# A change to a kernel

A Trainium2 kernel in Tile. Each change is traced through the code before it is run; then its result is given, and at the end why.

## The reference

~~~python
import jax, jax.numpy as jnp
from jax import lax
import numpy as np
D_MODEL = 2048
BATCH = 1
SEQ = 128
DEPTH = 1
DEC_BATCH = 1
DEC_SEQ = 512
PAST_LEN = 128
GRID_W = 64
N_HEADS = 8
QK_NOPE_DIM = 128
ROPE_DIM = 64
V_DIM = 128
KV_RANK = 256
ATTN_W = N_HEADS * V_DIM
CONV_W = D_MODEL - ATTN_W
CONV_K = 3
Q_COLS = N_HEADS * (QK_NOPE_DIM + ROPE_DIM)
IN_COLS = Q_COLS + KV_RANK + ROPE_DIM + 3 * CONV_W
D_FF = -(-8 * D_MODEL // (3 * 256)) * 256
Q_BLOCK = 128
ROPE_THETA = 10000.0
EPS = 1e-6
kernel_name = "hybrid_mla_shortconv_diffusion_step"
def _rms_norm(x, g):
    xf = x.astype(jnp.float32)
    y = xf * lax.rsqrt(jnp.mean(xf * xf, axis=-1, keepdims=True) + EPS)
    return (y * g.astype(jnp.float32)).astype(x.dtype)
def _axial_rope(length):
    rows = length // GRID_W
    row = jnp.repeat(jnp.arange(rows, dtype=jnp.float32), GRID_W)
    col = jnp.tile(jnp.arange(GRID_W, dtype=jnp.float32), rows)
    n_freq = ROPE_DIM // 4
    inv = ROPE_THETA ** (-jnp.arange(n_freq, dtype=jnp.float32) / n_freq)
    ang = jnp.concatenate([row[:, None] * inv, col[:, None] * inv], axis=-1)
    return jnp.cos(ang), jnp.sin(ang)
def _apply_rope(x, cos, sin):
    xf = x.astype(jnp.float32)
    x1, x2 = xf[..., :ROPE_DIM // 2], xf[..., ROPE_DIM // 2:]
    return jnp.concatenate([x1 * cos - x2 * sin, x2 * cos + x1 * sin], axis=-1).astype(x.dtype)
def _decompress(ckv, w_uk, w_uv):
    return (jnp.einsum('blr,rhd->blhd', ckv, w_uk),
            jnp.einsum('blr,rhd->blhd', ckv, w_uv))
def _attention(q_nope, q_rope, k_nope, k_rope, v):
    b, lq, h, _ = q_nope.shape
    nb = lq // Q_BLOCK
    scale = (QK_NOPE_DIM + ROPE_DIM) ** -0.5
    qn = q_nope.reshape(b, nb, Q_BLOCK, h, QK_NOPE_DIM).transpose(1, 0, 2, 3, 4)
    qr = q_rope.reshape(b, nb, Q_BLOCK, h, ROPE_DIM).transpose(1, 0, 2, 3, 4)
    def block(args):
        qn_b, qr_b = args
        s = (jnp.einsum('bqhd,bkhd->bhqk', qn_b, k_nope)
             + jnp.einsum('bqhr,bkr->bhqk', qr_b, k_rope))
        p = jax.nn.softmax(s.astype(jnp.float32) * scale, axis=-1).astype(v.dtype)
        return jnp.einsum('bhqk,bkhd->bqhd', p, v)
    o = lax.map(block, (qn, qr))
    return o.transpose(1, 0, 2, 3, 4).reshape(b, lq, h * V_DIM)
def _short_conv(bg, cg, u, w):
    z = cg * u
    zp = jnp.pad(z, ((0, 0), (1, 1), (0, 0)))
    y = zp[:, :-2] * w[0] + zp[:, 1:-1] * w[1] + zp[:, 2:] * w[2]
    return bg * y
def _layer(x, mod, rope, ctx_ckv, ctx_kr, w_in, g_kv, w_uk, w_uv, w_conv,
           g_attn_out, g_conv_out, w_out, g_norm1, g_norm2, w_gate_up, w_down):
    b, l, _ = x.shape
    shift1, scale1, gate1, shift2, scale2, gate2 = jnp.split(mod, 6, axis=-1)
    h = _rms_norm(x, g_norm1) * (1 + scale1) + shift1
    proj = h @ w_in
    o1 = Q_COLS
    o2 = o1 + KV_RANK
    o3 = o2 + ROPE_DIM
    q, ckv, kr, bg, cg, u = jnp.split(proj, [o1, o2, o3, o3 + CONV_W, o3 + 2 * CONV_W], axis=-1)
    ckv = _rms_norm(ckv, g_kv)
    q = q.reshape(b, l, N_HEADS, QK_NOPE_DIM + ROPE_DIM)
    q_nope, q_rope = q[..., :QK_NOPE_DIM], q[..., QK_NOPE_DIM:]
    k_nope, v = _decompress(ckv, w_uk, w_uv)
    if rope is None:
        k_rope = kr
    else:
        cos, sin = rope
        q_rope = _apply_rope(q_rope, cos[None, :, None, :], sin[None, :, None, :])
        kr_lat = _apply_rope(kr, cos[None], sin[None])
        ck_nope, cv = _decompress(ctx_ckv, w_uk, w_uv)
        k_nope = jnp.concatenate([ck_nope, k_nope], axis=1)
        v = jnp.concatenate([cv, v], axis=1)
        k_rope = jnp.concatenate([ctx_kr, kr_lat], axis=1)
    attn = _attention(q_nope, q_rope, k_nope, k_rope, v)
    conv = _short_conv(bg, cg, u, w_conv)
    mixed = jnp.concatenate([_rms_norm(attn, g_attn_out), _rms_norm(conv, g_conv_out)], axis=-1) @ w_out
    x = x + gate1 * mixed
    h2 = _rms_norm(x, g_norm2) * (1 + scale2) + shift2
    gte, up = jnp.split(h2 @ w_gate_up, 2, axis=-1)
    x = x + gate2 * ((jax.nn.silu(gte) * up) @ w_down)
    return x, ckv, kr
def setup_inputs(seed: int = 0) -> dict:
    key = jax.random.key(seed)
    ks = jax.random.split(key, 24)
    f32 = jnp.float32
    def nrm(k, shape, s=1.0):
        return jax.random.normal(k, shape, f32) * s
    def gain(k, shape):
        return 1.0 + 0.05 * jax.random.normal(k, shape, f32)
    return {
        'x_prompt': nrm(ks[0], (BATCH, SEQ, D_MODEL)),
        'x_sample': nrm(ks[1], (DEC_BATCH, DEC_SEQ, D_MODEL)),
        'cache_ckv': nrm(ks[2], (DEC_BATCH, DEPTH, PAST_LEN, KV_RANK)),
        'cache_krope': nrm(ks[3], (DEC_BATCH, DEPTH, PAST_LEN, ROPE_DIM)),
        'c': nrm(ks[4], (DEC_BATCH, D_MODEL)),
        'c_ctx': nrm(ks[5], (D_MODEL,)),
        'w_ada': nrm(ks[6], (DEPTH, D_MODEL, 6 * D_MODEL), 0.5 * D_MODEL ** -0.5),
        'b_ada': nrm(ks[7], (DEPTH, 6 * D_MODEL), 0.02),
        'g_norm1': gain(ks[8], (DEPTH, D_MODEL)),
        'w_in': nrm(ks[9], (DEPTH, D_MODEL, IN_COLS), D_MODEL ** -0.5),
        'g_kv': gain(ks[10], (DEPTH, KV_RANK)),
        'w_uk': nrm(ks[11], (DEPTH, KV_RANK, N_HEADS, QK_NOPE_DIM), KV_RANK ** -0.5),
        'w_uv': nrm(ks[12], (DEPTH, KV_RANK, N_HEADS, V_DIM), KV_RANK ** -0.5),
        'w_conv': nrm(ks[13], (DEPTH, CONV_K, CONV_W), CONV_K ** -0.5),
        'g_attn_out': gain(ks[14], (DEPTH, ATTN_W)),
        'g_conv_out': gain(ks[15], (DEPTH, CONV_W)),
        'w_out': nrm(ks[16], (DEPTH, D_MODEL, D_MODEL), D_MODEL ** -0.5),
        'g_norm2': gain(ks[17], (DEPTH, D_MODEL)),
        'w_gate_up': nrm(ks[18], (DEPTH, D_MODEL, 2 * D_FF), D_MODEL ** -0.5),
        'w_down': nrm(ks[19], (DEPTH, D_FF, D_MODEL), D_FF ** -0.5),
        'g_final': gain(ks[20], (D_MODEL,)),
    }
def reference(x_prompt, x_sample, cache_ckv, cache_krope, c, c_ctx, w_ada, b_ada, g_norm1,
              w_in, g_kv, w_uk, w_uv, w_conv, g_attn_out, g_conv_out, w_out, g_norm2,
              w_gate_up, w_down, g_final):
    rope = _axial_rope(x_sample.shape[1])
    xp, xs = x_prompt, x_sample
    new_ckv, new_kr = [], []
    for l in range(DEPTH):
        mod_ctx = (jax.nn.silu(c_ctx) @ w_ada[l] + b_ada[l])[None, None, :]
        mod_lat = (jax.nn.silu(c) @ w_ada[l] + b_ada[l])[:, None, :]
        ws = (w_in[l], g_kv[l], w_uk[l], w_uv[l], w_conv[l], g_attn_out[l], g_conv_out[l],
              w_out[l], g_norm1[l], g_norm2[l], w_gate_up[l], w_down[l])
        xp, ckv_l, kr_l = _layer(xp, mod_ctx, None, None, None, *ws)
        new_ckv.append(ckv_l)
        new_kr.append(kr_l)
        xs, _, _ = _layer(xs, mod_lat, rope, cache_ckv[:, l], cache_krope[:, l], *ws)
    y_prompt = _rms_norm(xp, g_final)
    y_sample = _rms_norm(xs, g_final)
    new_ckv_arr = jnp.stack(new_ckv, axis=1)
    new_kr_arr = jnp.stack(new_kr, axis=1)
    return (y_prompt, y_sample, new_ckv_arr, new_kr_arr)
_drawn_inputs = setup_inputs
def setup_inputs(seed=0):
    import zlib
    import numpy as np
    out = dict(_drawn_inputs(seed))
    spreads = {}
    factors = {'cache_krope': 3.351, 'g_attn_out': 5.654, 'g_conv_out': 5.62, 'g_norm2': 4.099}
    for name, (base, spread) in spreads.items():
        noise = np.random.default_rng([zlib.crc32(name.encode()), seed]).standard_normal(out[name].shape)
        drawn = base * np.exp(spread * noise) if base else spread * noise
        out[name] = __import__('jax').numpy.asarray(drawn.astype(out[name].dtype))
    for name, factor in factors.items():
        out[name] = (out[name] * factor).astype(out[name].dtype)
    return out
~~~

## The kernel

This version passes the check below.

~~~python
from contextlib import ExitStack
import numpy as np
import concourse.bacc as bacc
import concourse.bass as bass
import concourse.tile as tile
from concourse import mybir
from concourse.bass_utils import run_bass_kernel_spmd
F32 = mybir.dt.float32
F32R = mybir.dt.float32r
AF = mybir.ActivationFunctionType
ALU = mybir.AluOpType
AX = mybir.AxisListType
P = 128
D = 2048
KT = D // P
NH = 8
NOPE = 128
ROPE = 64
KVR = 256
CW = 1024
DFF = 5632
NMID = DFF // P
CHUNK = 4
NCH = NMID // CHUNK
S = 512
C = 128
QK = NOPE + ROPE
SCALE = QK ** -0.5
EPS = 1e-6
GRID_W = 64
NR, NT = 54, 6
NEARLY = 8
GROUPS = [[0]] + [[k, k + 1] for k in range(1, 15, 2)] + [[15]]
RATES = (1.25, 0.0, 1.0, 1.0, 1.6)
LAG = 1
_OFF = {}
_n = 0
for _name, _w in (("bada", 2 * 96), ("g1", 2 * KT), ("g2", 2 * KT), ("gkv", 2),
                  ("gattn", 8), ("gconv", 8), ("gfin", KT), ("wconv", 24), ("ident", P),
                  ("ctx", 2 * P), ("ctxkr", P), ("sel", 4)):
    _OFF[_name] = (_n, _n + _w)
    _n += _w
NCONST = _n
def build(nc, a):
    with tile.TileContext(nc) as tc, ExitStack() as es:
        pool = es.enter_context(tc.tile_pool(name="sb", bufs=1))
        psum = es.enter_context(tc.tile_pool(name="ps", bufs=1, space=bass.MemoryType.PSUM))
        _emit(nc, tc, pool, psum, a)
class _Halves:
    def __init__(self, t0, t1):
        self.t = (t0, t1)
    def __getitem__(self, key):
        return self.t[key[1]][key[0], key[2]]
def _emit(nc, tc, pool, psum, a):
    V, A, T, G = nc.vector, nc.scalar, nc.tensor, nc.gpsimd
    def R(dtype=F32, shape=(P, 2, 320), name="r"):
        return pool.tile(list(shape), dtype, name=name, tag="R", bufs=NR)
    def T1(dtype=F32, shape=(P, 2, 320), name="t1"):
        return pool.tile(list(shape), dtype, name=name, tag="T1", bufs=NT)
    def T2(dtype=F32, shape=(P, 2, 320), name="t2"):
        return pool.tile(list(shape), dtype, name=name, tag="T2", bufs=NT)
    def tagged(tag, shape, bufs, dtype=F32):
        return pool.tile(list(shape), dtype, name=tag, tag=tag, bufs=bufs)
    def small(shape, name, bufs=2):
        return tagged(name, shape, bufs)
    def psA():
        return psum.tile([P, 2, 512], F32, name="psA", tag="psA", bufs=2)
    def psB():
        return psum.tile([P, 512], F32, name="psB", tag="psB", bufs=4)
    def sam(t):
        return t[:, :, 0:256]
    def pro(t):
        return t[:, :, 256:320]
    def row(t):
        return t[:, :, 0:320]
    def two(ap, n):
        return ap.rearrange("p (j n) -> p j n", j=2)
    PARTS = ((0, sam), (1, pro))
    def last_of(engine):
        return next(i for i in reversed(nc.cur_bb.bb.instructions) if i.engine == engine.engine)
    class after:
        def __init__(self, *ins):
            self.c = [tc.issue_after(i) for i in ins]
        def __enter__(self):
            for c in self.c:
                c.__enter__()
        def __exit__(self, *e):
            for c in self.c:
                c.__exit__(*e)
    def split(hi, lo, src):
        A.copy(hi, src)
        return V.tensor_tensor(lo, src, hi.bitcast(F32), op=ALU.subtract)
    def split_mul(hi, lo, src, s):
        A.mul(hi, src, s)
        V.scalar_tensor_tensor(lo, src, s, hi.bitcast(F32), op0=ALU.mult, op1=ALU.subtract)
    def load(src, shape):
        raw = tagged("wr", shape, 3)
        nc.sync.dma_start(raw, src)
        return raw
    def wsplit(raw):
        hi, lo = tagged("wh", raw.shape, 4, F32R), tagged("wl", raw.shape, 4, F32R)
        newest[V] = split(hi, lo, raw).ins
        background()
        return hi, lo
    def mm3(out, w, x, first, last, n=320, halves=(0, 1)):
        for i, (p, q) in enumerate(((0, 0), (0, 1), (1, 0))):
            for j in halves:
                newest[T] = T.matmul(out[:, j, 0:n], w[p], x[q][:, j, 0:n], start=first and i == 0, stop=last and i == 2).ins
    cc = pool.tile([P, KT, 2], F32, name="cc")
    nc.sync.dma_start(cc, a["cc"])
    const = pool.tile([P, NCONST], F32, name="const")
    def cst(name, *dims):
        lo, hi = _OFF[name]
        ap = const[:, lo:hi]
        if len(dims) == 2:
            ap = ap.rearrange("p (a b) -> p a b", a=dims[0])
        return ap
    ident = cst("ident")
    bada = cst("bada", 96, 2)
    ones = pool.tile([P, P], F32, name="ones")
    G.memset(ones, 1.0)
    eps = pool.tile([P, 1], F32, name="eps")
    G.memset(eps, EPS)
    sc = pool.tile([P, KT, 2], F32, name="sc")
    scp = R(F32, (P, KT, 32))
    G.memset(scp, 0.0)
    A.activation(sc, cc, AF.Silu)
    A.copy(scp[:, :, 0:2], sc)
    mod1 = pool.tile([P, KT, 2, 2], F32, name="mod1")
    mod2 = pool.tile([P, 64, 2], F32, name="mod2")
    def rstd(ssq, width, halves=(0, 1), out=None, wide=False):
        out = out or R()
        v, t = T2(), T1()
        pa = psA() if wide else None
        ps = {j: pa[:, j, 0:320] if wide else psB()[:, 0:320] for j in halves}
        for j in halves:
            T.matmul(ps[j], ones, ssq[:, j, :], start=True, stop=True)
        for j in halves:
            A.activation(t[:, j, :], ps[j], AF.Ln, bias=eps, scale=1.0 / width)
            V.tensor_scalar(v[:, j, :], ps[j], 1.0 / width, EPS, op0=ALU.mult, op1=ALU.add)
        hs = slice(halves[0], halves[-1] + 1)
        vv, tt, oo = v[:, hs, :], t[:, hs, :], out[:, hs, :]
        A.activation(oo, tt, AF.Exp, scale=-0.5)
        V.tensor_tensor(tt, oo, oo, op=ALU.mult)
        V.scalar_tensor_tensor(tt, tt, -0.5, vv, op0=ALU.mult, op1=ALU.mult)
        V.scalar_tensor_tensor(oo, tt, 1.5, oo, op0=ALU.add, op1=ALU.mult)
        return out
    def add_sq(acc, t, first, e=G):
        if first:
            A.activation(acc, t, AF.Square)
        else:
            q = T2()
            qv = q if len(t.shape) == 3 else q[:, 0, :]
            A.activation(qv, t, AF.Square)
            e.tensor_tensor(acc, acc, qv, op=ALU.add)
    def ada1(g):
        pb = psB()
        for q in range(4):
            w = load(a["ada1"][g, q], (P, 4, 256))
            for k in (0, 2):
                for j in range(4):
                    kk = k + j // 2
                    T.matmul(pb[32 * j:32 * j + 32, 0:P], scp[:, 4 * q + kk, :], w[:, kk, (j % 2) * P:(j % 2 + 1) * P],
                             start=q + k == 0, stop=q + k == 5)
        if g == 0:
            nc.sync.dma_start(const, a["const"])
        ev = small([P, 256], "ev", 1)
        A.copy(ev[:, 0:P], pb[:, 0:P])
        T.matmul(pb[:, 256:260], ev[:, 0:P], cst("sel"), start=True, stop=True)
        b = const[:, _OFF["bada"][0]:_OFF["bada"][0] + 64].rearrange("p (s k v) -> p k s v", s=2, v=2)[:, g]
        V.tensor_tensor(mod1[:, g], two(pb[:, 256:260], 2), b, op=ALU.add)
        V.scalar_tensor_tensor(mod1[:, g, 1], mod1[:, g, 1], 1.0, cst("g1", KT, 2)[:, g, :], op0=ALU.add, op1=ALU.mult)
    def ada2(b):
        acc = [tagged("acc", (P, 512), 2) for _ in range(2)]
        for q in range(8):
            w = tagged("aw", (P, 2, 512), 2)
            nc.sync.dma_start(w, a["ada2"][b, q])
            for kk in range(2):
                k = 2 * q + kk
                with after(newest[V]):
                    for v in range(2):
                        if k == 0:
                            V.tensor_scalar(acc[v], w[:, kk], sc[:, k, v:v + 1], None, op0=ALU.mult)
                        else:
                            V.scalar_tensor_tensor(acc[v], w[:, kk], sc[:, k, v:v + 1], acc[v],
                                                   op0=ALU.mult, op1=ALU.add)
                yield
        yield
        yield
        with after(newest[T]):
            pb = psB()
            for v in range(2):
                for j in range(4):
                    T.matmul(pb[32 * j:32 * j + 32, v * P:(v + 1) * P], ones[:, 0:32], acc[v][:, j * P:(j + 1) * P],
                             start=True, stop=True)
            ev = small([P, 256], "ev", 1)
            A.copy(ev, pb[:, 0:256])
        yield
        with after(newest[T]):
            for v in range(2):
                T.transpose(pb[:, 256 + v * P:256 + (v + 1) * P], ev[:, v * P:(v + 1) * P], ident)
            col = pb[:, 256:512].rearrange("p (v j x) -> p j v x", v=2, j=4)[:, :, :, 0]
            fs = slice(4 * b, 4 * b + 4)
            V.tensor_tensor(mod2[:, fs, :], col, bada[:, 32 + 4 * b:36 + 4 * b, :], op=ALU.add)
            if 8 <= b < 12:
                g = cst("g2", KT, 2)[:, 4 * (b - 8):4 * (b - 8) + 4, :]
                V.scalar_tensor_tensor(mod2[:, fs, :], mod2[:, fs, :], 1.0, g, op0=ALU.add, op1=ALU.mult)
    newest = {}
    def ada2_steps():
        prev = iter(())
        for b in (0, 1, 2, 3, 4, 8, 5, 9, 6, 10, 7, 11, 12, 13, 14, 15):
            gen = ada2(b)
            for _ in range(16):
                next(gen)
                next(prev, None)
                yield b
            prev = gen
        for _ in prev:
            yield b
    steps = ada2_steps()
    credit = [0.0, 0.0]
    def background(rate=None):
        credit[0] += credit[1]
        while credit[0] >= 1:
            credit[0] -= 1
            next(steps, None)
    def rest_of_background():
        for _ in steps:
            pass
    def modulate(xk, sh, sc_):
        hi, lo = R(F32R, (P, 2, 322)), R(F32R, (P, 2, 322))
        for v, f in PARTS:
            split_mul(f(hi), f(lo), f(xk), sc_[:, v:v + 1])
        split(hi[:, :, 320:322], lo[:, :, 320:322], sh.unsqueeze(2).broadcast_to([P, 2, 2]))
        return hi, lo
    def scaled(ps, r, out=None):
        t, c2 = out or T1(), small([P, 2], "c2", 4)
        if isinstance(ps, _Halves):
            for j in range(2):
                V.tensor_tensor(t[:, j, :], ps[:, j, 0:320], r[:, j, :], op=ALU.mult)
                V.tensor_copy(c2[:, j:j + 1], ps[:, j, 320:321])
        else:
            V.tensor_tensor(t, row(ps), r, op=ALU.mult)
            V.tensor_copy(c2, ps[:, :, 320])
        return t, c2
    def finish(ps, r, out=None):
        t, c2 = scaled(ps, r)
        o = R() if out is None else None
        for v, f in PARTS:
            A.activation(f(o) if out is None else out[v], f(t), AF.Identity, bias=c2[:, v:v + 1])
        return o
    hs = []
    part = [None] * NEARLY
    ssq = R()
    ada1(0)
    for gi, ks in enumerate(GROUPS):
        ws = {}
        for k in ks:
            x = T1()
            nc.sync.dma_start(x, a["x"][k])
            raw = tagged("aw", (P, NEARLY, P), 2)
            nc.sync.dma_start(raw, a["w_early"][k])
            hs.append(modulate(x, mod1[:, k, 0], mod1[:, k, 1]))
            add_sq(ssq, x, k == 0)
            for i in range(2):
                ws[k, i] = wsplit(raw[:, 4 * i:4 * i + 4, :])
        if gi + 1 < len(GROUPS):
            for k in GROUPS[gi + 1]:
                ada1(k)
        for m in range(NEARLY):
            ps = psA()
            for k in ks:
                mm3(ps, [t[:, m % 4, :] for t in ws[k, m // 4]], hs[k], k == ks[0], k == ks[-1], 322)
            if gi == 0:
                part[m] = R(F32, (P, 2, 322))
                V.tensor_copy(part[m], ps[:, :, 0:322])
            else:
                V.tensor_tensor(part[m], ps[:, :, 0:322], part[m], op=ALU.add)
    r1 = rstd(ssq, D)
    cos, sin = R(F32, (P, 2, 256)), R(F32, (P, 2, 256))
    nc.sync.dma_start(cos, a["rope"][0])
    nc.sync.dma_start(sin, a["rope"][1])
    def rope(p):
        o, t = R(), T2(F32, (P, 2, 256))
        V.tensor_tensor(sam(o), sam(p), cos, op=ALU.mult)
        for q in range(4):
            i, o_ = 32 * q, 32 * (q ^ 1)
            V.tensor_tensor(t[o_:o_ + 32], sam(p)[i:i + 32], sin[i:i + 32], op=ALU.mult)
        V.tensor_tensor(sam(o), sam(o), t, op=ALU.add)
        A.copy(pro(o), pro(p))
        return o
    ckv_h, ckv_l = [R(F32R, (P, 640)) for _ in range(2)], [R(F32R, (P, 640)) for _ in range(2)]
    ckvp = pool.tile([P, 2, C], F32, name="ckvp")
    kr_h, kr_l = R(F32R, (P, 640)), R(F32R, (P, 640))
    krp = [pool.tile([P, C], F32, name=f"krp{i}") for i in range(2)]
    qr, qn = [], []
    def early_ckv():
        ps = [finish(part[i], r1) for i in range(2)]
        q = R()
        add_sq(q, ps[0], True)
        add_sq(q, ps[1], False, V)
        rk = rstd(q, KVR)
        ctx = cst("ctx", 2, P)
        for i in range(2):
            n = T1()
            V.scalar_tensor_tensor(n, ps[i], cst("gkv")[:, i:i + 1], rk, op0=ALU.mult, op1=ALU.mult)
            split(ckv_h[i][:, 0:128], ckv_l[i][:, 0:128], ctx[:, i, :])
            split(two(ckv_h[i][:, 128:640], 256), two(ckv_l[i][:, 128:640], 256), sam(n))
            A.copy(two(ckvp[:, i, :], 64), pro(n))
        nc.scalar.dma_start(a["o_ckv"], ckvp)
    def early_kr():
        ko = rope(finish(part[2], r1))
        split(kr_h[:, 0:128], kr_l[:, 0:128], cst("ctxkr"))
        split(two(kr_h[:, 128:640], 256), two(kr_l[:, 128:640], 256), sam(ko))
        for i in range(2):
            G.memset(krp[i], 0.0)
            A.copy(two(krp[i][64 * i:64 * i + 64, :], 64), pro(ko)[64 * i:64 * i + 64])
        nc.scalar.dma_start(a["o_kr"], krp[0][0:64, :])
    def early_qr():
        qr.append(rope(finish(part[3 + len(qr)], r1)))
    def early_qn():
        qn.append(finish(part[7], r1))
    early = [early_ckv, early_kr, early_qr, early_qr, early_qr, early_qr, early_qn]
    def proj(w, xs, pieces=(0, 1), n=320):
        ps = psA()
        for i in pieces:
            raw = load(w[i], (P, 8, P))
            for kk in range(8):
                if kk % 4 == 0:
                    ws = wsplit(raw[:, kk:kk + 4, :])
                mm3(ps, [t[:, kk % 4, :] for t in ws], xs[8 * (i - pieces[0]) + kk], i == pieces[0] and kk == 0,
                    i == pieces[-1] and kk == 7, n)
        return ps
    def seq(t):
        return two(t[:, 0:S], 256), two(t[:, S:640], 64)
    credit[1] = RATES[0]
    wcv = cst("wconv", 8, 3)
    conv = []
    cssq = R()
    for c in range(8):
        z, y = T2(F32, (P, 640)), T2(F32, (P, 640))
        finish(proj(a["w_rest"][3 * c], hs, n=322), r1, seq(z))
        t, c2 = scaled(proj(a["w_rest"][3 * c + 1], hs, n=322), r1)
        for v, f in PARTS:
            V.scalar_tensor_tensor(seq(z)[v], f(t), c2[:, v:v + 1], seq(z)[v], op0=ALU.add, op1=ALU.mult)
        A.mul(y, z, wcv[:, c, 1:2])
        for lo, hi in ((0, S), (S, 640)):
            V.scalar_tensor_tensor(y[:, lo + 1:hi], z[:, lo:hi - 1], wcv[:, c, 0:1], y[:, lo + 1:hi],
                                   op0=ALU.mult, op1=ALU.add)
            V.scalar_tensor_tensor(y[:, lo:hi - 1], z[:, lo + 1:hi], wcv[:, c, 2:3], y[:, lo:hi - 1],
                                   op0=ALU.mult, op1=ALU.add)
        t, c2 = scaled(proj(a["w_rest"][3 * c + 2], hs, n=322), r1, R())
        for v, f in PARTS:
            V.scalar_tensor_tensor(f(t), f(t), c2[:, v:v + 1], seq(y)[v], op0=ALU.add, op1=ALU.mult)
        conv.append(t)
        if early:
            early.pop(0)()
        add_sq(cssq, t, c == 0)
    for h in range(1, NH):
        qn.append(finish(proj(a["w_rest"][23 + h], hs, n=322), r1))
    del hs
    def kv_pair(pr):
        raw = load(a["w_kv"][pr], (P, 2, 2, 256))
        uk, uv = wsplit(raw[:, 0]), wsplit(raw[:, 1])
        def keys(e):
            cs = slice(e * P, (e + 1) * P)
            ps = psA()
            for r in range(2):
                mm3(ps, [t[:, r, cs] for t in uk], (two(ckv_h[r], 320), two(ckv_l[r], 320)), r == 0, r == 1)
            kh, kl = R(F32R), R(F32R)
            split(kh, kl, row(ps))
            pb = psB()
            for r in range(2):
                T.matmul(pb[:, 0:C], raw[:, 0, r, cs], ckvp[:, r, :], start=r == 0, stop=r == 1)
            kp = small([P, C], "kp")
            A.copy(kp, pb[:, 0:C])
            return kh, kl, kp
        vh, vl = [R(F32R, (P, 5, P)) for _ in range(2)], [R(F32R, (P, 5, P)) for _ in range(2)]
        for t0 in (0, 2, 4):
            n = min(2, 5 - t0)
            pb = psB()
            pv = pb.rearrange("p (t e d) -> p t e d", t=2, e=2)
            for t in range(t0, t0 + n):
                out = pb[:, (t - t0) * 256:(t - t0 + 1) * 256]
                ts = slice(t * P, (t + 1) * P)
                for r in range(2):
                    T.matmul(out, ckv_h[r][:, ts], uv[0][:, r, :], start=r == 0, stop=False)
                    T.matmul(out, ckv_h[r][:, ts], uv[1][:, r, :], start=False, stop=False)
                    T.matmul(out, ckv_l[r][:, ts], uv[0][:, r, :], start=False, stop=r == 1)
            for e in range(2):
                split(vh[e][:, t0:t0 + n, :], vl[e][:, t0:t0 + n, :], pv[:, 0:n, e, :])
        pb = psB()
        for r in range(2):
            T.matmul(pb[:, 0:256], ckvp[:, r, :], raw[:, 1, r, :], start=r == 0, stop=r == 1)
        vp = small([P, 256], "vp")
        A.copy(vp, pb[:, 0:256])
        qp = small([P, C], "qrp")
        A.mul(two(qp, 64), pro(qr[pr]), SCALE)
        return keys, [(vh[e], vl[e], vp[:, e * P:(e + 1) * P]) for e in range(2)], qp
    def q_split(h):
        pr, e = h // 2, h % 2
        qh, ql, qs = R(F32R, (P, S)), R(F32R, (P, S)), R(F32R, (P, S))
        split_mul(two(qh, 256), two(ql, 256), sam(qn[h]), SCALE)
        a0, b0 = 64 * e, 64 * (1 - e)
        split_mul(two(qs[a0:a0 + 64, :], 256), two(qs[b0:b0 + 64, :], 256), sam(qr[pr])[a0:a0 + 64], SCALE)
        qp = small([P, C], "qnp")
        A.mul(two(qp, 64), pro(qn[h]), SCALE)
        return qh, ql, qs, qp
    anchor = []
    def softmax(s, p):
        nm, sm = small([P, 1], "nm", 4), small([P, 1], "sm", 4)
        i = V.tensor_reduce(nm, s, axis=AX.XY if len(s.shape) == 3 else AX.X, op=ALU.max, negate=True)
        anchor[:] = [A.activation(p, s, AF.Exp, bias=nm, accum_out=sm).ins, i.ins]
        V.reciprocal(sm, sm)
        V.tensor_scalar(p, p, sm, None, op0=ALU.mult)
    attn = []
    assq = R()
    def scores(h, k, q, qrp, j):
        kh, kl, kp = k
        qh, ql, qs, qnp = q
        out = []
        for t in (2 * j, 2 * j + 1):
            ts = slice(t * P, (t + 1) * P)
            ps = psA()
            for i, (st, mv) in enumerate(((qh, kh), (qh, kl), (ql, kh), (qs, two(kr_h, 320)), (qs, two(kr_l, 320)))):
                for i2 in range(2):
                    T.matmul(ps[:, i2, 0:320], st[:, ts], mv[:, i2, :], start=i == 0, stop=i == 4)
            p = T1()
            softmax(row(ps), p)
            out.append(p.rearrange("p a b -> p (a b)"))
        if j:
            pb = psB()
            T.matmul(pb[:, 0:C], qnp, kp, start=True, stop=False)
            T.matmul(pb[:, 0:C], qrp, krp[h % 2], start=False, stop=True)
            p = small([P, C], "pp")
            softmax(pb[:, 0:C], p)
            out.append(p)
        return out
    def values(h, v, j, p):
        vh, vl, vp = v
        if j == 0:
            attn.append(R())
        o = attn[h]
        po = psB()
        for k0 in (0, 2, 4):
            n = min(2, 5 - k0)
            pb = psB()
            for k in range(n):
                for t in range(2):
                    T.transpose(pb[:, k * 256 + t * P:k * 256 + (t + 1) * P], p[t][:, (k0 + k) * P:(k0 + k + 1) * P], ident)
            ph, pl = T2(F32R, (P, 2, 256)), T2(F32R, (P, 2, 256))
            split(ph[:, 0:n, :], pl[:, 0:n, :], two(pb, 256)[:, 0:n, :])
            for k in range(n):
                for i, (st, mv) in enumerate(((vh, ph), (vh, pl), (vl, ph))):
                    T.matmul(po[:, 0:256], st[:, k0 + k, :], mv[:, k, :], start=k0 + k == 0 and i == 0,
                             stop=k0 + k == 4 and i == 2)
        A.copy(o[:, j, 0:256], po[:, 0:256])
        if j:
            pb = psB()
            T.transpose(pb[:, 0:C], p[2], ident)
            pt = small([P, C], "pt")
            A.copy(pt, pb[:, 0:C])
            T.matmul(pb[:, 256:256 + C], vp, pt, start=True, stop=True)
            A.copy(pro(o), two(pb[:, 256:256 + C], 64))
            add_sq(assq, o, h == 0)
    def gains(ts, g):
        res = []
        for i, t in enumerate(ts):
            hl = R(F32R), R(F32R)
            split_mul(*hl, t, g[:, i:i + 1])
            res.append(hl)
        return res
    credit[1] = RATES[1]
    kv = kv_pair(0)
    k = kv[0](0)
    with after(last_of(A), last_of(V)):
        q = q_split(0)
    late = []
    todo = []
    for h in range(NH):
        for j in range(2):
            if len(todo) >= LAG:
                values(*todo.pop(0))
            p = scores(h, k, q, kv[2], j)
            todo.append((h, kv[1][h % 2], j, p))
            if h == 5 and j == 1:
                late = list(anchor)
            if j == 0 and h + 1 < NH:
                with after(*anchor):
                    kv2 = kv_pair(h // 2 + 1) if h % 2 else kv
                    k2, q2 = kv2[0]((h + 1) % 2), q_split(h + 1)
        if h + 1 < NH:
            kv, k, q = kv2, k2, q2
    while todo:
        values(*todo.pop(0))
    def add_gated(ps, r, m):
        t = T1()
        V.tensor_tensor(t, row(ps), r, op=ALU.mult)
        for v, f in PARTS:
            V.scalar_tensor_tensor(f(x1[m]), f(t), mod2[:, m, v:v + 1], f(x1[m]), op0=ALU.mult, op1=ALU.add)
    x1 = []
    credit[1] = RATES[2]
    with after(*late):
        rc = rstd(cssq, CW)
        ns = gains(conv, cst("gconv"))
        del conv
        for m in range(KT):
            ps = proj(a["w_out"][m], ns, (0,))
            x1.append(R())
            nc.sync.dma_start(x1[m], a["x"][m])
            add_gated(ps, rc, m)
    with after(last_of(A), last_of(V)):
        ns = gains(attn, cst("gattn"))
    del attn
    ra = rstd(assq, CW)
    ssq = R()
    hs = []
    ps2, raw2, ws2 = [], [], []
    def first_two(k):
        if k == 0:
            ps2.extend(_Halves(psB(), psB()) for _ in range(2))
        if k % 8 == 0:
            raw2[:] = [load(a["w_gu"][m, k // 8], (P, 8, P)) for m in range(2)]
        if k % 4 == 0:
            ws2[:] = [wsplit(t[:, k % 8:k % 8 + 4, :]) for t in raw2]
        for m in range(2):
            mm3(ps2[m], [w[:, k % 4, :] for w in ws2[m]], hs[k], k == 0, k == KT - 1, 322)
    credit[1] = RATES[3]
    for m in range(KT):
        add_gated(proj(a["w_out"][m], ns, (1,)), ra, m)
        add_sq(ssq, x1[m], m == 0, G if m < KT - 2 else V)
        hs.append(modulate(x1[m], mod2[:, 16 + m, :], mod2[:, 32 + m, :]))
        if m >= 8:
            first_two(m - 8)
    for k in range(8, KT):
        first_two(k)
    del ns
    r2 = rstd(ssq, D, wide=True)
    def gate(ps, r=None):
        s = R()
        if r is None:
            A.activation(s, row(ps), AF.Silu)
        else:
            t, c2 = scaled(ps, r)
            for v, f in PARTS:
                A.activation(f(s), f(t), AF.Silu, bias=c2[:, v:v + 1])
        return s
    def up(s, ps, r=None):
        if r is None:
            V.tensor_tensor(s, row(ps), s, op=ALU.mult)
        else:
            t, c2 = scaled(ps, r)
            for v, f in PARTS:
                V.scalar_tensor_tensor(f(s), f(t), c2[:, v:v + 1], f(s), op0=ALU.add, op1=ALU.mult)
        hl = T1(F32R), T2(F32R)
        split(*hl, s)
        return hl
    for k in range(KT):
        xr, h = T1(), T2()
        V.tensor_tensor(xr, x1[k], r2, op=ALU.mult)
        for v, f in PARTS:
            A.activation(f(h), f(xr), AF.Identity, bias=mod2[:, 16 + k, v:v + 1], scale=mod2[:, 32 + k, v:v + 1])
        hs[k] = R(F32R), R(F32R)
        split(*hs[k], h)
    credit[1] = RATES[4]
    mids = [up(gate(ps2[0], r2), ps2[1], r2)]
    del ps2
    def mid(m):
        s = gate(proj(a["w_gu"][2 * m], hs))
        return up(s, proj(a["w_gu"][2 * m + 1], hs))
    def add_down(ps, m, js):
        for v, cs in ((0, slice(0, 256)), (1, slice(256, 320))):
            V.scalar_tensor_tensor(x1[m][:, js, cs], ps[:, :, cs], mod2[:, 48 + m, v:v + 1], x1[m][:, js, cs],
                                   op0=ALU.mult, op1=ALU.add)
    def down(c, mids, mps):
        for mp in mps:
            raw = load(a["w_down"][c, mp], (P, 2, CHUNK, P))
            for e in range(2):
                ps = psA()
                ws = wsplit(raw[:, e])
                for kk in range(CHUNK):
                    mm3(ps, [t[:, kk, :] for t in ws], mids[kk], kk == 0, kk == CHUNK - 1)
                add_down(ps, 2 * mp + e, slice(0, 2))
    for c in range(NCH):
        if c > 0:
            mids = [mid(CHUNK * c)]
            rest_of_background()
            down(c - 1, prev, range(8))
        mids += [mid(CHUNK * c + i) for i in range(1, CHUNK)]
        prev = mids
    ws = []
    for mp in range(8):
        raw = load(a["w_down"][NCH - 1, mp], (P, 2, CHUNK, P))
        for e in range(2):
            hl = [t.rearrange("p a b -> p (a b)")[:, 0:512].rearrange("p (k m) -> p k m", m=P) for t in hs[2 * mp + e]]
            split(*hl, raw[:, e])
            ws.append(hl)
    fssq, rf = R(), R()
    def out_y(m, j):
        o = R(F32, (P, 320), "o")
        V.scalar_tensor_tensor(o, x1[m][:, j, :], cst("gfin")[:, m:m + 1], rf[:, j, :], op0=ALU.mult, op1=ALU.mult)
        nc.sync.dma_start(a["o_y"][m, j], o)
    for j in range(2):
        for m in range(KT):
            pb = psB().unsqueeze(1)
            for kk in range(CHUNK):
                for i, (p, q) in enumerate(((0, 0), (0, 1), (1, 0))):
                    T.matmul(pb[:, 0, 0:320], ws[m][p][:, kk, :], mids[kk][q][:, j, :],
                             start=kk + i == 0, stop=kk == CHUNK - 1 and i == 2)
            add_down(pb, m, slice(j, j + 1))
            add_sq(fssq[:, j, :], x1[m][:, j, :], m == 0, V)
            if j:
                out_y(m, 0)
        rstd(fssq, D, (j,), rf)
    for m in range(KT):
        out_y(m, 1)
def _cols(w, m):
    return np.ascontiguousarray(w.reshape(2, 8, P, m, P).transpose(3, 0, 2, 1, 4))
def _feat(v):
    return v.reshape(-1, P).T
def _select():
    s = np.zeros((P, 4), np.float32)
    for j in range(4):
        for v in range(2):
            s[32 * j + v, 2 * (j % 2) + v] = 1.0
    return s
def _tables():
    rows = S // GRID_W
    row = np.repeat(np.arange(rows, dtype=np.float32), GRID_W)
    col = np.tile(np.arange(GRID_W, dtype=np.float32), rows)
    nf = ROPE // 4
    inv = np.float32(10000.0) ** (-np.arange(nf, dtype=np.float32) / np.float32(nf))
    ang = np.concatenate([row[:, None] * inv, col[:, None] * inv], axis=-1).astype(np.float32)
    cos, sin = np.cos(ang).T, np.sin(ang).T
    return np.ascontiguousarray(np.stack([np.concatenate([cos] * 4), np.concatenate([sin, -sin] * 2)])
                                .reshape(2, P, 2, 256).astype(np.float32))
def _arrays(i):
    i = {k: np.asarray(v) for k, v in i.items()}
    d = {}
    xs, xp = i["x_sample"][0], i["x_prompt"][0]
    x = np.concatenate([xs[:256], xp[:64], xs[256:], xp[64:]])
    d["x"] = np.ascontiguousarray(x.T.reshape(KT, P, 2, 320))
    dup = lambda v: np.repeat(_feat(v)[:, :, None], 2, axis=2).reshape(P, -1)
    ctxT = i["cache_ckv"][0, 0].T
    krT = i["cache_krope"][0, 0].T
    d["const"] = np.ascontiguousarray(np.concatenate([
        dup(i["b_ada"][0]), dup(i["g_norm1"][0]), dup(i["g_norm2"][0]),
        _feat(i["g_kv"][0]), _feat(i["g_attn_out"][0]), _feat(i["g_conv_out"][0]), _feat(i["g_final"]),
        i["w_conv"][0].T.reshape(8, P, 3).transpose(1, 0, 2).reshape(P, -1),
        np.eye(P, dtype=np.float32),
        ctxT.reshape(2, P, P).transpose(1, 0, 2).reshape(P, -1),
        np.concatenate([krT, krT]),
        _select(),
    ], axis=1))
    d["cc"] = np.ascontiguousarray(np.stack([_feat(i["c"][0]), _feat(i["c_ctx"])], axis=2))
    wa = i["w_ada"][0]
    d["ada1"] = np.ascontiguousarray(wa[:, :2 * D].reshape(4, 4, P, 2, KT, P).transpose(4, 0, 2, 1, 3, 5)
                                     .reshape(KT, 4, P, 4, 256))
    d["ada2"] = np.ascontiguousarray(wa[:, 2 * D:].reshape(8, 2, P, 16, 512).transpose(3, 0, 2, 1, 4))
    w = i["w_in"][0]
    o1 = NH * QK
    o2 = o1 + KVR
    o3 = o2 + ROPE
    heads = w[:, :o1].reshape(D, NH, QK)
    kr = w[:, o2:o3]
    early = np.concatenate([w[:, o1:o2], kr, kr, heads[:, :, NOPE:].reshape(D, -1), heads[:, :NEARLY - 7, :NOPE].reshape(D, -1)], axis=1)
    d["w_early"] = np.ascontiguousarray(early.reshape(KT, P, NEARLY, P))
    bg, cg, u = (w[:, o3 + n * CW:o3 + (n + 1) * CW].reshape(D, 8, P) for n in range(3))
    trip = np.stack([u, cg, bg], axis=2).reshape(D, -1)
    d["w_rest"] = _cols(np.concatenate([trip, heads[:, NEARLY - 7:, :NOPE].reshape(D, -1)], axis=1), 39 - NEARLY)
    uk, uv = i["w_uk"][0].reshape(2, P, 4, 256), i["w_uv"][0].reshape(2, P, 4, 256)
    d["w_kv"] = np.ascontiguousarray(np.stack([uk, uv]).transpose(3, 2, 0, 1, 4))
    wo = i["w_out"][0]
    d["w_out"] = _cols(np.concatenate([wo[CW:], wo[:CW]]), KT)
    gu = i["w_gate_up"][0].reshape(D, 2, NMID, P).transpose(0, 2, 1, 3).reshape(D, -1)
    d["w_gu"] = _cols(gu, 2 * NMID)
    d["w_down"] = np.ascontiguousarray(i["w_down"][0].reshape(NCH, CHUNK, P, 8, 2, P).transpose(0, 3, 2, 4, 1, 5))
    d["rope"] = _tables()
    return d
_OUTS = {"o_y": (KT, 2, P, 320), "o_ckv": (P, 2, C), "o_kr": (ROPE, C)}
def kernel(**inputs):
    arrays = _arrays(inputs)
    nc = bacc.Bacc("TRN2", target_bir_lowering=False, num_devices=1, dynamic_dma_scratch_size=1024)
    aps = {n: nc.dram_tensor(n, v.shape, F32, kind="ExternalInput").ap() for n, v in arrays.items()}
    for n, s in _OUTS.items():
        aps[n] = nc.dram_tensor(n, s, F32, kind="ExternalOutput").ap()
    build(nc, aps)
    res = run_bass_kernel_spmd(nc, [arrays], core_ids=[0]).results[0]
    y = res["o_y"].transpose(0, 2, 1, 3).reshape(D, 2, 320)
    ys = np.ascontiguousarray(y[:, :, :256].reshape(D, S).T)[None]
    yp = np.ascontiguousarray(y[:, :, 256:].reshape(D, C).T)[None]
    ckv = np.ascontiguousarray(res["o_ckv"].transpose(2, 1, 0).reshape(C, KVR))[None, None]
    kr = np.ascontiguousarray(res["o_kr"].T)[None, None]
    return yp, ys, ckv, kr
~~~

## The check

Each version is built for the chip and then run in the instruction-level simulator with its race detector on. The run must end, and the outputs must be finite and agree with the reference within bounds. A version can fail by a data race, a semaphore race, a deadlock, NaN or inf, wrong values, a read of memory that it has not written, or a refusal by the build. The simulator fills memory that was never written with NaN and refuses most reads of bytes that still belong to an earlier tile. Tile gives a tile its slot at its first write; tiles of one tag take their slots in the order in which the code first writes them, while other ready work may be reordered; a deadlock over slots is found when the kernel is built. The race detector takes semaphore waits and drains, with what follows from them, as order. Queue order serves between TensorE's matmuls and transposes, except in the row-tile case below; on another engine it does not order a compute instruction's write after an earlier compute instruction's read, whatever the distance. It also counts as data races, when nothing orders them, two engines on one PSUM bank and 32-partition quadrant, reads included; two matmuls from different row tiles of one tiling mode into one bank and quadrant; and two Pool instructions in which different Q7 cores both read or both write the same 16 partitions, the cores being counted from each operand's start partition. A wait on an engine's compute instruction covers its earlier compute instructions. Most reads of SBUF or PSUM bytes last written under another tensor's name are refused, padding included.

## Change 1, to the kernel above

~~~diff
--- before.py
+++ after.py
@@ -31,7 +31,7 @@
 NR, NT = 54, 6
 NEARLY = 8
 GROUPS = [[0]] + [[k, k + 1] for k in range(1, 15, 2)] + [[15]]
-RATES = (1.25, 0.0, 1.0, 1.0, 1.6)
+RATES = (1.25, 0.0, 1.0, 0.6, 1.6)
 LAG = 1
 _OFF = {}
 _n = 0
@@ -42,7 +42,7 @@
     _n += _w
 NCONST = _n
 def build(nc, a):
-    with tile.TileContext(nc) as tc, ExitStack() as es:
+    with tile.TileContext(nc, schedule_with_timeline_sim=True) as tc, ExitStack() as es:
         pool = es.enter_context(tc.tile_pool(name="sb", bufs=1))
         psum = es.enter_context(tc.tile_pool(name="ps", bufs=1, space=bass.MemoryType.PSUM))
         _emit(nc, tc, pool, psum, a)
@@ -106,8 +106,12 @@
         for i, (p, q) in enumerate(((0, 0), (0, 1), (1, 0))):
             for j in halves:
                 newest[T] = T.matmul(out[:, j, 0:n], w[p], x[q][:, j, 0:n], start=first and i == 0, stop=last and i == 2).ins
+    def fetch(dst, src):
+        with after(newest[nc.sync]):
+            newest[nc.sync] = nc.sync.dma_start(dst, src).ins
+    newest = {}
     cc = pool.tile([P, KT, 2], F32, name="cc")
-    nc.sync.dma_start(cc, a["cc"])
+    newest[nc.sync] = nc.sync.dma_start(cc, a["cc"]).ins
     const = pool.tile([P, NCONST], F32, name="const")
     def cst(name, *dims):
         lo, hi = _OFF[name]
@@ -156,14 +160,20 @@
     def ada1(g):
         pb = psB()
         for q in range(4):
-            w = load(a["ada1"][g, q], (P, 4, 256))
-            for k in (0, 2):
+            if q % 2:
+                ws = [T2(F32, (P, 2, 256)) for _ in range(2)]
+                for i in range(2):
+                    fetch(ws[i], a["ada1"][g, q, :, 2 * i:2 * i + 2])
+            else:
+                w = tagged("wr", (P, 4, 256), 3)
+                fetch(w, a["ada1"][g, q])
+                ws = [w[:, 0:2], w[:, 2:4]]
+            for i in range(2):
                 for j in range(4):
-                    kk = k + j // 2
-                    T.matmul(pb[32 * j:32 * j + 32, 0:P], scp[:, 4 * q + kk, :], w[:, kk, (j % 2) * P:(j % 2 + 1) * P],
-                             start=q + k == 0, stop=q + k == 5)
+                    T.matmul(pb[32 * j:32 * j + 32, 0:P], scp[:, 4 * q + 2 * i + j // 2, :],
+                             ws[i][:, j // 2, (j % 2) * P:(j % 2 + 1) * P], start=q + i == 0, stop=q + i == 4)
         if g == 0:
-            nc.sync.dma_start(const, a["const"])
+            fetch(const, a["const"])
         ev = small([P, 256], "ev", 1)
         A.copy(ev[:, 0:P], pb[:, 0:P])
         T.matmul(pb[:, 256:260], ev[:, 0:P], cst("sel"), start=True, stop=True)
@@ -205,7 +215,6 @@
             if 8 <= b < 12:
                 g = cst("g2", KT, 2)[:, 4 * (b - 8):4 * (b - 8) + 4, :]
                 V.scalar_tensor_tensor(mod2[:, fs, :], mod2[:, fs, :], 1.0, g, op0=ALU.add, op1=ALU.mult)
-    newest = {}
     def ada2_steps():
         prev = iter(())
         for b in (0, 1, 2, 3, 4, 8, 5, 9, 6, 10, 7, 11, 12, 13, 14, 15):
@@ -257,9 +266,9 @@
         ws = {}
         for k in ks:
             x = T1()
-            nc.sync.dma_start(x, a["x"][k])
+            fetch(x, a["x"][k])
             raw = tagged("aw", (P, NEARLY, P), 2)
-            nc.sync.dma_start(raw, a["w_early"][k])
+            fetch(raw, a["w_early"][k])
             hs.append(modulate(x, mod1[:, k, 0], mod1[:, k, 1]))
             add_sq(ssq, x, k == 0)
             for i in range(2):
@@ -359,6 +368,7 @@
     for h in range(1, NH):
         qn.append(finish(proj(a["w_rest"][23 + h], hs, n=322), r1))
     del hs
+    rc = rstd(cssq, CW, out=cssq)
     def kv_pair(pr):
         raw = load(a["w_kv"][pr], (P, 2, 2, 256))
         uk, uv = wsplit(raw[:, 0]), wsplit(raw[:, 1])
@@ -479,11 +489,11 @@
     todo = []
     for h in range(NH):
         for j in range(2):
-            if len(todo) >= LAG:
-                values(*todo.pop(0))
             p = scores(h, k, q, kv[2], j)
             todo.append((h, kv[1][h % 2], j, p))
-            if h == 5 and j == 1:
+            if len(todo) > LAG:
+                values(*todo.pop(0))
+            if h == 5 and j == 0:
                 late = list(anchor)
             if j == 0 and h + 1 < NH:
                 with after(*anchor):
@@ -501,7 +511,6 @@
     x1 = []
     credit[1] = RATES[2]
     with after(*late):
-        rc = rstd(cssq, CW)
         ns = gains(conv, cst("gconv"))
         del conv
         for m in range(KT):
@@ -512,7 +521,7 @@
     with after(last_of(A), last_of(V)):
         ns = gains(attn, cst("gattn"))
     del attn
-    ra = rstd(assq, CW)
+    ra = rstd(assq, CW, out=assq)
     ssq = R()
     hs = []
     ps2, raw2, ws2 = [], [], []
@@ -555,23 +564,16 @@
         hl = T1(F32R), T2(F32R)
         split(*hl, s)
         return hl
-    for k in range(KT):
-        xr, h = T1(), T2()
-        V.tensor_tensor(xr, x1[k], r2, op=ALU.mult)
-        for v, f in PARTS:
-            A.activation(f(h), f(xr), AF.Identity, bias=mod2[:, 16 + k, v:v + 1], scale=mod2[:, 32 + k, v:v + 1])
-        hs[k] = R(F32R), R(F32R)
-        split(*hs[k], h)
     credit[1] = RATES[4]
     mids = [up(gate(ps2[0], r2), ps2[1], r2)]
     del ps2
-    def mid(m):
-        s = gate(proj(a["w_gu"][2 * m], hs))
-        return up(s, proj(a["w_gu"][2 * m + 1], hs))
-    def add_down(ps, m, js):
-        for v, cs in ((0, slice(0, 256)), (1, slice(256, 320))):
-            V.scalar_tensor_tensor(x1[m][:, js, cs], ps[:, :, cs], mod2[:, 48 + m, v:v + 1], x1[m][:, js, cs],
-                                   op0=ALU.mult, op1=ALU.add)
+    def mid(m, r=None):
+        n = 320 if r is None else 322
+        s = gate(proj(a["w_gu"][2 * m], hs, n=n), r)
+        return up(s, proj(a["w_gu"][2 * m + 1], hs, n=n), r)
+    def add_down(ps, m):
+        for v, f in PARTS:
+            V.scalar_tensor_tensor(f(x1[m]), f(ps), mod2[:, 48 + m, v:v + 1], f(x1[m]), op0=ALU.mult, op1=ALU.add)
     def down(c, mids, mps):
         for mp in mps:
             raw = load(a["w_down"][c, mp], (P, 2, CHUNK, P))
@@ -580,11 +582,21 @@
                 ws = wsplit(raw[:, e])
                 for kk in range(CHUNK):
                     mm3(ps, [t[:, kk, :] for t in ws], mids[kk], kk == 0, kk == CHUNK - 1)
-                add_down(ps, 2 * mp + e, slice(0, 2))
-    for c in range(NCH):
-        if c > 0:
+                add_down(ps, 2 * mp + e)
+    mids += [mid(i, r2) for i in range(1, CHUNK)]
+    prev, mids = mids, [mid(CHUNK, r2)]
+    rest_of_background()
+    down(0, prev, range(8))
+    for k in range(KT):
+        xr, h = T1(), T2()
+        V.tensor_tensor(xr, x1[k], r2, op=ALU.mult)
+        for v, f in PARTS:
+            A.activation(f(h), f(xr), AF.Identity, bias=mod2[:, 16 + k, v:v + 1], scale=mod2[:, 32 + k, v:v + 1])
+        hs[k] = R(F32R), R(F32R)
+        split(*hs[k], h)
+    for c in range(1, NCH):
+        if c > 1:
             mids = [mid(CHUNK * c)]
-            rest_of_background()
             down(c - 1, prev, range(8))
         mids += [mid(CHUNK * c + i) for i in range(1, CHUNK)]
         prev = mids
@@ -595,25 +607,60 @@
             hl = [t.rearrange("p a b -> p (a b)")[:, 0:512].rearrange("p (k m) -> p k m", m=P) for t in hs[2 * mp + e]]
             split(*hl, raw[:, e])
             ws.append(hl)
-    fssq, rf = R(), R()
-    def out_y(m, j):
-        o = R(F32, (P, 320), "o")
-        V.scalar_tensor_tensor(o, x1[m][:, j, :], cst("gfin")[:, m:m + 1], rf[:, j, :], op0=ALU.mult, op1=ALU.mult)
-        nc.sync.dma_start(a["o_y"][m, j], o)
-    for j in range(2):
+    def rstd_tokens(ssq, n):
+        ps, c = psB(), n // P
+        v, t, y = (small([P, 3], s)[:, 0:c] for s in ("rv", "rt", "ry"))
+        col = ps[:, n:n + c]
+        for i in range(c):
+            T.matmul(col[:, i:i + 1], ssq[:, i * P:(i + 1) * P], ones[:, 0:1], start=True, stop=True)
+        A.activation(t, col, AF.Sqrt, bias=eps, scale=1.0 / D)
+        V.tensor_scalar(v, col, 1.0 / D, EPS, op0=ALU.mult, op1=ALU.add)
+        V.reciprocal(y, t)
+        V.tensor_tensor(t, y, y, op=ALU.mult)
+        V.scalar_tensor_tensor(t, t, -0.5, v, op0=ALU.mult, op1=ALU.mult)
+        V.scalar_tensor_tensor(y, t, 1.5, y, op0=ALU.add, op1=ALU.mult)
+        for i in range(c):
+            T.matmul(ps[:, i * P:(i + 1) * P], y[:, i:i + 1].broadcast_to([P, P]), ident, start=True, stop=True)
+        return ps[:, 0:n]
+    def out_y(ms, cs, n, off, rf):
+        o = R(F32, (P, len(ms), n), "o")
+        for i, m in enumerate(ms):
+            V.scalar_tensor_tensor(two(o[:, i], n // 2), x1[m][:, :, cs], cst("gfin")[:, m:m + 1], two(rf, n // 2),
+                                   op0=ALU.mult, op1=ALU.mult)
+        nc.sync.dma_start(a["o_y"][:, ms[0]:ms[-1] + 1, off:off + n], o)
+    rf = None
+    for c0, c1, off in ((128, 320, 0), (0, 128, 384)):
+        n = 2 * (c1 - c0)
+        fssq = R(F32, (P, n))
         for m in range(KT):
-            pb = psB().unsqueeze(1)
+            pb = psB()
             for kk in range(CHUNK):
                 for i, (p, q) in enumerate(((0, 0), (0, 1), (1, 0))):
-                    T.matmul(pb[:, 0, 0:320], ws[m][p][:, kk, :], mids[kk][q][:, j, :],
+                    T.matmul(two(pb[:, 0:n], n // 2), ws[m][p][:, kk, :], mids[kk][q][:, :, c0:c1],
                              start=kk + i == 0, stop=kk == CHUNK - 1 and i == 2)
-            add_down(pb, m, slice(j, j + 1))
-            add_sq(fssq[:, j, :], x1[m][:, j, :], m == 0, V)
-            if j:
-                out_y(m, 0)
-        rstd(fssq, D, (j,), rf)
-    for m in range(KT):
-        out_y(m, 1)
+            newest[T] = last_of(T)
+            for v, lo, hi in ((0, c0, min(c1, 256)), (1, 256, c1)):
+                if lo < hi:
+                    xo = x1[m][:, :, lo:hi]
+                    V.scalar_tensor_tensor(xo, two(pb[:, 0:n], n // 2)[:, :, lo - c0:hi - c0], mod2[:, 48 + m, v:v + 1], xo,
+                                           op0=ALU.mult, op1=ALU.add)
+            sq = two(fssq if m == 0 else T2(F32, (P, n)), n // 2)
+            A.activation(sq, x1[m][:, :, c0:c1], AF.Square)
+            newest[V] = last_of(V)
+            if m:
+                e = V if m > KT - 3 else G
+                e.tensor_tensor(two(fssq, n // 2), two(fssq, n // 2), sq, op=ALU.add)
+            if off and m == 2:
+                with after(newest[T]):
+                    rf = rstd_tokens(last, 384)
+            if off and m >= 4:
+                with after(newest[V]):
+                    for i in range((m - 4) * 4 // 3, (m - 3) * 4 // 3):
+                        out_y([i], slice(128, 320), 384, 0, rf)
+        last = fssq
+    rf = rstd_tokens(last, 256)
+    for ms in ([0], [1], [2, 3], [4, 5], [6, 7], [8, 9], [10, 11], [12, 13], [14], [15]):
+        out_y(ms, slice(0, 128), 256, 384, rf)
 def _cols(w, m):
     return np.ascontiguousarray(w.reshape(2, 8, P, m, P).transpose(3, 0, 2, 1, 4))
 def _feat(v):
@@ -677,7 +724,7 @@
     d["w_down"] = np.ascontiguousarray(i["w_down"][0].reshape(NCH, CHUNK, P, 8, 2, P).transpose(0, 3, 2, 4, 1, 5))
     d["rope"] = _tables()
     return d
-_OUTS = {"o_y": (KT, 2, P, 320), "o_ckv": (P, 2, C), "o_kr": (ROPE, C)}
+_OUTS = {"o_y": (P, KT, S + C), "o_ckv": (P, 2, C), "o_kr": (ROPE, C)}
 def kernel(**inputs):
     arrays = _arrays(inputs)
     nc = bacc.Bacc("TRN2", target_bir_lowering=False, num_devices=1, dynamic_dma_scratch_size=1024)
@@ -686,9 +733,10 @@
         aps[n] = nc.dram_tensor(n, s, F32, kind="ExternalOutput").ap()
     build(nc, aps)
     res = run_bass_kernel_spmd(nc, [arrays], core_ids=[0]).results[0]
-    y = res["o_y"].transpose(0, 2, 1, 3).reshape(D, 2, 320)
-    ys = np.ascontiguousarray(y[:, :, :256].reshape(D, S).T)[None]
-    yp = np.ascontiguousarray(y[:, :, 256:].reshape(D, C).T)[None]
+    y = res["o_y"].transpose(1, 0, 2).reshape(D, S + C)
+    a, b = y[:, :384].reshape(D, 2, 192), y[:, 384:].reshape(D, 2, P)
+    ys = np.ascontiguousarray(np.concatenate([b, a[:, :, :P]], axis=2).reshape(D, S).T)[None]
+    yp = np.ascontiguousarray(a[:, :, P:].reshape(D, C).T)[None]
     ckv = np.ascontiguousarray(res["o_ckv"].transpose(2, 1, 0).reshape(C, KVR))[None, None]
     kr = np.ascontiguousarray(res["o_kr"].T)[None, None]
     return yp, ys, ckv, kr
~~~

### Trace

1. The diff, hunk by hunk.
- `RATES[3]` goes from 1.0 to 0.6, so fewer background steps are traced in the second `w_out` loop.
- `TileContext` gets `schedule_with_timeline_sim=True`.
- `fetch` chains SP loads through `newest[nc.sync]`, and `newest` is created earlier.
- `ada1` loads its odd quarters into two T2 tiles (P,2,256) instead of a "wr" tile.
- `x`, `w_early` and `const` go through `fetch`.
- `rc` is computed before attention and `ra` after it, each in place in its sum tile.
- In attention, `scores` comes before `values`; `late` is taken at h=5, j=0.
- The rewrite of `hs` moves behind `down(0)`; `mid(1..4)` take `r2` and n=322.
- The tail splits columns 128:320 and 0:128, adds `rstd_tokens` (small tags rv, rt, ry; psB), and `o_y` becomes (P,16,640).

2. Does the lower rate let a read of `mod2` be traced before its write? A block at position p of the order 0,1,2,3,4,8,5,9,6,10,7,11,… spends 16 steps and finishes at the fourth step of its successor, step 16(p+1)+4. The conv part has 24 projections and the queries 7, each with 4 `wsplit`: 124 × 1.25 = 155 steps. Attention adds 0. The first `w_out` loop adds 16 × 2 × 1.0 = 32, which gives 187. Its gates need blocks 0 to 3, done at step 68. In the second loop `modulate` at m=12 needs block 7 (position 10, step 180) and block 11 (position 11, step 196). By then 13 projections × 2 plus `first_two(0)` × 2 = 28 calls have been traced: 16.8, so 16 steps, total 203. This covers 196 with seven to spare. At m=8, block 10 needs 164, already past. Gate2 (blocks 12 to 15) is read first in `down(0)`, and `rest_of_background()` stands before it.

3. Does `ada1` still sum the same products? Old `kk = k + j // 2` with k = 0, 2 equals `2 * i + j // 2`. The tile `ws[i]` holds rows 2i and 2i+1, indexed by `j // 2`. `start` is true at q+i = 0 only, and `stop` at q=3, i=1 only. Each j writes its own 32-partition quadrant, and the Trainium skill's PSUM page has `first_mm` clear the bits per bank and written quadrant, so the four groups do not clear each other.

4. Can the SP chain close a slot cycle? The chain follows code order: per group x, aw, x, aw, then the `ada1` quarters. A T2 tile of `ada1` may wait for an `add_sq` square six tiles back; that square needs an `x` loaded earlier in the chain. Two T2 tiles are held at a time per quarter. An aw load needs the `wsplit` reads of the previous group, whose wh/wl slots come free from the matmuls of the group before it. Every wait points to earlier code. Background credit is 0 during this phase, so no other aw user stands in between.

5. In-place `rstd(cssq, CW, out=cssq)`: the ones-matmuls read `ssq` for both halves, and Exp then writes `oo` from `t`, itself derived from those PSUM results. The last `add_sq` into `cssq` is traced before it. The same holds for `assq`, whose last add is in `values(7,1)`, drained by `while todo`.

6. Attention slots. One score pair holds two T1 tiles. With pair n-1 pending, pair n brings four; the next scores bring six at most, and NT = 6. The oldest pair is read by `values` traced before that next call. "pp" is written only at j=1: two buffers suffice. Pair 0's `vp` is read last at h=2, j=0; pair 2's is first written at h=3. R is first written in unchanged order, because `scores` takes no R. Does `late` taken earlier matter? It is an ordering edge to an older instruction, which cannot point forward.

7. `mid(m, r2)`: old `hs` tiles are (P,2,322), so n=322 fills column 320, which `scaled` copies; column 320 of half j carries the shift of variant j. R holds 32 old hs + 16 x1 + r2 + one `s`, under 54. In `mid(4)`, T1 has four `prev` tiles, two scaled temporaries, and then the new hi takes the gate's freed slot. New `hs` of 320 columns are read only by `mid(5)` on, with n=320.

8. Tail matmuls: the first pass has n = 384, output [P,2,192] in one 2 KiB bank and moving `[:, :, 128:320]`, 384 columns, under 512. The update pieces are 128:256 with gate variant 0 and 256:320 with variant 1. The second pass has n = 256, and its second piece has lo=256, hi=128 and is skipped. `sq` is `fssq` at m=0, so the sum is written before the first add.

9. `rstd_tokens`: `col` sits at 384:387, or 256:258, within 512. Each single matmul starts and overwrites; a cleared bit harms nothing, since data stay. ScalarE and VectorE both read `col`'s bank: is that a bank race? They are accesses to one PSUM tile by two engines, which Tile serializes per bank. The broadcast matmul yields out[m,n] = y[n]; it needs `y`, which depends on both reads. One Newton step follows Sqrt and reciprocal, so values stay accurate.

10. `out_y` has one PSUM input, `rf`, and SBUF otherwise, as the skill's PSUM page requires of VectorE. For m=4..15, the ranges `(m-4)*4//3` to `(m-3)*4//3` run 0..16 without a gap. `rf` exists from m=2. It holds one of four psB slots while the loop rotates over the others. The widest R tile `o`, 2 × 256 = 512 elements, is under 644.

11. DRAM: columns 0:384 and 384:640 are disjoint per m and cover 640. The host takes `a` as (D,2,192) with tokens 128:256 plus the prompt, and `b` as tokens 0:128; the concatenation restores 256 per half.

12. Space, padded to 32 bytes: R 54 × 2592 = 139968; T1, T2 30720; wr 12288; wh, wl 16384; aw 8192; acc 4096; ev 1024; c2 128; const 3328; the other fixed tiles 1568; ckvp, krp 2048; kp to pt 7168; nm, sm 256: 227168. rv, rt, ry add 192, giving 227360 against 229376 − 1024 = 228352.

13. Forecast: no fault stands. The riskiest new access is the read of `mod2` for m=12 under the lower rate, closed by 203 steps against 196. What remains open is the builder's treatment of the scheduling option and of the 3-D matmul operands.

Verdict before the run: it passes the check (chance of passing: 82 in 100).

### Result

The version gave wrong values.

~~~text
output 0 (1, 128, 2048): relative error 6.069e-01 (under 2e-2 is asked for); farthest at (0, 47, 1824): 0.9071018099784851 for -6.358648300170898
output 1 (1, 512, 2048): relative error 6.341e-01 (under 2e-2 is asked for); farthest at (0, 172, 839): 3.007002830505371 for -5.567601680755615
output 2 (1, 1, 128, 256): relative error 5.666e-07 (under 2e-2 is asked for); farthest at (0, 0, 73, 21): 0.32883360981941223 for 0.3288309872150421
output 3 (1, 1, 128, 64): relative error 5.682e-07 (under 2e-2 is asked for); farthest at (0, 0, 92, 27): -3.1404531002044678 for -3.140455961227417
~~~

## Trying a fix

The message gives relative errors of 6.069e-01 and 6.341e-01 for outputs 0 and 1, the prompt and sample results; outputs 2 and 3 agree, and they leave the layer before attention. The change moved the rewrite of `hs` behind `down(0, prev, range(8))`. That call's `add_down` adds the gated products of the first four middle tiles into every `x1[m]`. The rewrite then forms `xr` as `x1[k]` times `r2`, so `mid(5)` to `mid(43)` read a normalised input that already holds a quarter-chunk sum it should not hold, with an `r2` taken before it. Step 7 checked only columns and slots. A repair must read each `x1[k]` before `down(0)` updates it. Placing the pair `2 * mp`, `2 * mp + 1` just ahead of that `mp` keeps the rewrite interleaved with `down(0)`.

~~~diff
--- before.py
+++ after.py
@@ -587,5 +587,4 @@
     prev, mids = mids, [mid(CHUNK, r2)]
     rest_of_background()
-    down(0, prev, range(8))
     for k in range(KT):
         xr, h = T1(), T2()
@@ -595,4 +594,6 @@
         hs[k] = R(F32R), R(F32R)
         split(*hs[k], h)
+        if k % 2:
+            down(0, prev, (k // 2,))
     for c in range(1, NCH):
         if c > 1:
~~~

Each `down(0, prev, (k // 2,))` touches only `x1[k - 1]` and `x1[k]`, both already read, so all `hs` come from the unmodified `x1`. The new risk is slots: five T1 and five T2 tiles stay held by `prev` and `mids`, leaving one of each for `xr` and `h`, whose users are earlier in code. Old `hs` slots come free after `mid(4)`. A second value fault in the tail is possible, but its indexing checks out. Chance of passing: 90 in 100.

The patched version passed the check.

The run confirms the cause and cures the fault: each pair of `x1` tiles is read before its own `down` call. The patched version was not run on a chip. Only the placing of all of `down(0)` ahead of the rebuild is given up; putting the whole rebuild loop before `down(0)` would also read every `x1[k]` in time, though that order was not run. One phrase needs correcting: "a quarter-chunk sum" is the whole first chunk, four of 44 middle tiles.

## Why change 1 failed

The rule is the reference's: `h2` is formed once, from the residual before any MLP term. Before the change, the rebuild loop stood ahead of every `down`, so no `add_down` had yet written `x1`. Tile keeps the order in which the code writes and reads a tile, so it carried out the wrong program faithfully. A chip would be harmed too (not run there): that order computes another function.

The trace in hindsight. Step 7 went wrong. It closed with "New `hs` of 320 columns are read only by `mid(5)` on, with n=320", and silently took `x1[k]` to be the residual before the MLP. Step 1 had even noted that the rewrite of `hs` "moves behind `down(0)`", but no step asked who writes `x1` between the old place and the new one. The output operand `f(x1[m])` of `add_down` would have answered it. Step 13's "no fault stands" was false for the same reason.

The step count against `mod2` in step 2 and the byte sum in step 12 recount correctly.

To carry over. When a block that recomputes a tensor is moved past a call, list what that call updates in place and check whether the block reads any of it; Tile will faithfully order the wrong read after the write.
